# A change to a kernel

A Trainium2 kernel in raw Bass. Each change is traced through the code before it is run; then its result is given, and at the end why.

## The inputs

From the reference program:

~~~python
D_MODEL = 2048
BATCH = 1
SEQ = 256
DEPTH = 1
D_MIX = D_MODEL
D_RWKV = D_MIX // 2
RWKV_HEAD = 64
RWKV_HEADS = D_RWKV // RWKV_HEAD
D_POOL = D_MIX - D_RWKV
POOL_WINDOWS = (2, 4, 8, 16)
N_POOL_GROUPS = len(POOL_WINDOWS)
POOL_GROUP = D_POOL // N_POOL_GROUPS
DECAY_LORA = max(32, int(round(1.8 * D_RWKV ** 0.5 / 32)) * 32)
AAA_LORA = max(32, int(round(1.8 * D_RWKV ** 0.5 / 32)) * 32)
GATE_LORA = max(32, int(round(0.6 * D_RWKV ** 0.8 / 32)) * 32)
RWKV_SPLITS = (D_RWKV, 2 * D_RWKV, 3 * D_RWKV, 3 * D_RWKV + DECAY_LORA, 3 * D_RWKV + DECAY_LORA + AAA_LORA)
N_RWKV_COLS = 3 * D_RWKV + DECAY_LORA + AAA_LORA + GATE_LORA
D_IN = N_RWKV_COLS + D_POOL
D_FF = ((8 * D_MODEL // 3 + 255) // 256) * 256
CONV_WIDTH = 3
N_MOD = 6
RMS_EPS = 1e-6
GN_EPS = 64e-5
L2_EPS = 1e-12
D_CONV = D_MODEL // 2
N_HEADS = 16
N_KV_HEADS = 4
HEAD_DIM = 64
D_ATTN = N_HEADS * HEAD_DIM
D_KV = N_KV_HEADS * HEAD_DIM
WINDOW = 128
BLOCK = 128
ROPE_THETA = 10000.0
EPS = 1e-6
def setup_inputs(seed=0):
    out = dict(first_inputs(seed))
    for name, value in second_inputs(seed + 1).items():
        if name != "x":
            out[name + "_2"] = value
    return out
def setup_inputs(seed=0):
    import zlib
    import numpy as np
    out = dict(_drawn_inputs(seed))
    spreads = {}
    factors = {'a0': 3.887,
     'ln_x_w': 3.633,
     'ln_x_b': 8.0,
     'pool_b': 8.0,
     'conv_b': 7.147,
     'norm_mix_g_2': 2.962,
     'b_gate_2': 8.0,
     'sink_logits_2': 64.0,
     'norm_ffn_g_2': 14.03,
     'ffn_conv_b_2': 13.757,
     'norm_final_g_2': 7.875}
    for name, (base, spread) in spreads.items():
        noise = np.random.default_rng([zlib.crc32(name.encode()), seed]).standard_normal(out[name].shape)
        drawn = base * np.exp(spread * noise) if base else spread * noise
        out[name] = jnp.asarray(drawn.astype(out[name].dtype))
    for name, factor in factors.items():
        out[name] = (out[name] * factor).astype(out[name].dtype)
    return out
~~~

## The kernel

This version passes the check below. Parts that the changes do not touch are left out, as marked.

~~~python
from contextlib import ExitStack
import concourse.bass as bass
from concourse import mybir
ALU = mybir.AluOpType
ACT = mybir.ActivationFunctionType
AX = mybir.AxisListType
F32 = mybir.dt.float32
F32R = mybir.dt.float32r
P = 128
T = 256
DM = 2048
KT = DM // P
HEAD = 64
# ... lines 14 to 20 left out
CH = 64
CHUNK = 2048
HALF = CHUNK // 2
RING = 4
DKT = 15
NGROUP = 4
NQ = 16
NKV = 4
RMS_EPS = 1e-6
GN_EPS = 64e-5
L2_EPS = 1e-12
# ... lines 32 to 35 left out
SEGMENTS = 5
# ... lines 37 to 93 left out
N_CRES = 386
# ... lines 95 to 111 left out
    return HALF_STEPS.index(n) if n in HALF_STEPS else None
# ... lines 113 to 122 left out
FOUR_ORDER = {"wout": (0, 1, 2, 3, 8, 9, 10, 11, 12, 13, 14, 15, 4, 5, 6, 7), "up1": range(KT), "qkv": range(KT), "up2": range(KT)}
def blocks_program(nc, stream, x_in, param_in, lora_in, pool_w_in, pool_inv_in, res_in, wkv_in, att_in, out):
    with ExitStack() as ctx:
        def sb(name, shape, dt=F32):
            return ctx.enter_context(nc.sbuf_tensor(name, shape, dt))
        def sem(name):
            return ctx.enter_context(nc.semaphore(name))
# ... lines 130 to 134 left out
        x = sb("x", [P, KT, T])
        par = sb("par", [P, N_PARAM])
        res = sb("res", [P, N_CRES])
        mod = sb("mod", [P, 6, KT])
        gs = sb("gs", [P, 2, KT])
        om_mu = sb("om_mu", [P, 27])
        om_ka = sb("om_ka", [P, NR])
        pbs = sb("pbs", [P, NR])
# ... lines 143 to 149 stand in the diff
        joined = sb("joined", [P, 2, T])
        small = sb("small", [P, 32])
# ... lines 152 to 181 left out
        zmat = rec("zmat", [P, 8, CH])
# ... lines 183 to 193 left out
        t2 = rec("t2", [P, 2, T])
        dc = rec("dc", [P, 2, 4])
        cw = rec("cw", [P, N_CWKV])
        kk, bv, t1 = yb[:, 0:2], yb[:, 2:4], ft[:, :]
# ... lines 198 to 205 left out
        qkv = att("qkv", [P, 12, T])
# ... lines 207 to 213 left out
        prob = att("prob", [P, 2, 2, T])
        catt = att("catt", [P, N_CATT])
# ... lines 216 to 221 stand in the diff
        rms_eps = res[:, 384:385]
        gn_eps = res[:, 385:386]
        prodmask = cw[:, 0:256]
        eye = cw[:, 640:704]
        scanmask = cw[:, 704:960]
        cos, sin = catt[:, 0:256], catt[:, 256:512]
# ... lines 228 to 233 stand in the diff
        lora_loaded, wkv_loaded = sem("lora_loaded"), sem("wkv_loaded")
        pool_loaded, att_loaded = sem("pool_loaded"), sem("att_loaded")
        out_stored = sem("out_stored")
        hi_ready, lo_ready, half_used, tile_sum = sem("hi_ready"), sem("lo_ready"), sem("half_used"), sem("tile_sum")
        token_shifted, tapped, opened, gate_ready = sem("token_shifted"), sem("tapped"), sem("opened"), sem("gate_ready")
        ada_used, ada_copied, ada_turned, mod_ready = sem("ada_used"), sem("ada_copied"), sem("ada_turned"), sem("mod_ready")
        crep_ready, derived = sem("crep_ready"), sem("derived")
        sq_ready, ssq_ready, stat_ready, std_ready = sem("sq_ready"), sem("ssq_ready"), sem("stat_ready"), sem("std_ready")
        normed, ahi_ready, a_ready = sem("normed"), sem("ahi_ready"), sem("a_ready")
        xnew = sem("xnew")
        scaled, gated, silu_ready = sem("scaled"), sem("gated"), sem("silu_ready")
# ... lines 245 to 250 stand in the diff
        bonus_in, bonus_sum, bonus_added, prep_done = sem("bonus_in"), sem("bonus_sum"), sem("bonus_added"), sem("prep_done")
        products, products_masked, turned, tok_ready = sem("products"), sem("products_masked"), sem("turned"), sem("tok_ready")
        level_ready, level_z, level_zs, level_t, level_done = (
            sem("level_ready"), sem("level_z"), sem("level_zs"), sem("level_t"), sem("level_done"))
        wide_zero, widened, r_mm, r_ready, u_mm, u_ready = sem("wide_zero"), sem("widened"), sem("r_mm"), sem("r_ready"), sem("u_mm"), sem("u_ready")
        s_mm, s_ready, y_mm, y_ready = sem("s_mm"), sem("s_ready"), sem("y_mm"), sem("y_ready")
        mean_sum, centred, var_in, var_sum, gn_std, gn_out, mixed = (
            sem("mean_sum"), sem("centred"), sem("var_in"), sem("var_sum"), sem("gn_std"), sem("gn_out"), sem("mixed"))
        pool_z, pool_mm, pool_out = sem("pool_z"), sem("pool_mm"), sem("pool_out")
        rot_mm, roped, vt_mm, vt_ready = sem("rot_mm"), sem("roped"), sem("vt_mm"), sem("vt_ready")
        score_mm, masked, shifted, expd, divided = sem("score_mm"), sem("masked"), sem("shifted"), sem("expd"), sem("divided")
        av_mm, av_ready = sem("av_mm"), sem("av_ready")
        kk_half, kk_raw, normed_y, convolved = sem("kk_half"), sem("kk_raw"), sem("normed_y"), sem("convolved")
        yahi_ready, ya_ready, merged = sem("yahi_ready"), sem("ya_ready"), sem("merged")
        pt_mm, pt_ready, o_mm, oahi_ready, oa_ready = sem("pt_mm"), sem("pt_ready"), sem("o_mm"), sem("oahi_ready"), sem("oa_ready")
# ... lines 266 to 280 left out
        def pcol(name, n, count=1):
            return par[:, bass.ds(PCOL[name] + n, count)] if not isinstance(n, int) else par[:, PCOL[name] + n:PCOL[name] + n + count]
        def one(t, n):
            if isinstance(n, int):
                return t[:, n]
            return t[:, bass.ds(n, 1)].rearrange("p o n -> p (o n)")
        def col(t, n):
            return t[:, n:n + 1] if isinstance(n, int) else t[:, bass.ds(n, 1)]
        def flat(t):
            return t.rearrange("p a b -> p (a b)")
# ... lines 291 to 293 left out
        SUMS = ["x0", "x1", "x2", "x4", "x5"]
# ... lines 295 to 298 left out
            def link(ins):
                now["n"] += 1
                ins.then_inc(counter, 1)
                eng.wait_ge(counter, now["n"] + now["per"] * now["i"])
# ... lines 303 to 371 left out
        def _(pe):
# ... lines 373 to 376 left out
            def blocks_product(k, t, blocks, pair, starts, stops, ready=None):
                for n, (b, kt) in enumerate(blocks):
# ... lines 379 to 381 left out
                    last = n == len(blocks) - 1
# ... lines 383 to 409 left out
            def ada_chunk(r, n):
                kt = n % KT
# ... lines 412 to 414 left out
                src = raw[:, r % RING].rearrange("p k n -> p (k n)")
                for g in range(4):
                    mm = nc.tensor.matmul(ada[32 * g:32 * g + 32, :], crep[:, kt], src[:, 512 * g:512 * g + 512],
                                          start=kt == 0, stop=kt == KT - 1, tile_position=(0, 32 * g))
                mm.then_inc(ada_used, 1)
            def ada_turn(n):
                pe.wait_ge(ada_copied, n + 1)
                for b in range(4):
                    mm = nc.tensor.transpose(aux[:, b * P:(b + 1) * P], ada_row[:, b * P:(b + 1) * P], ident)
                mm.then_inc(ada_turned, 1)
# ... lines 425 to 440 stand in the diff
                for kt in range(KT):
                    ada_chunk(KT * v + kt, KT * v + kt)
                if v == 0:
                    ada_turn(0)
                else:
                    pe.wait_ge(mod_ready, 1)
# ... lines 447 to 452 stand in the diff
                if j >= 2:
                    pe.wait_ge(lora_out, 4 * (j - 2) + 4)
                for w, rows in enumerate((slice(0, LORA), slice(LORA, P))):
# ... lines 456 to 460 left out
            def lora_gate(j):
                pe.wait_ge(lora_out, 12 if j < 2 else 16)
                for p in range(2):
                    d = (2 * j + p) * P
                    dst = work[j % 4][:, p * T:(p + 1) * T]
# ... lines 466 to 469 left out
            def hold(signal, value):
                pe.wait_ge(signal, value)
                pe.sem_inc(pe_held, 1)
            def products_step(g):
                hold(prep_done, g + 1)
                for m in range(8):
                    q, p, hh = m // 4, m // 2 % 2, m % 2
                    rows = slice(64 * q, 64 * q + 64)
                    for e in range(2):
                        c = 2 * hh + e
                        for w in range(2):
                            dst = work[m // 2][64 * e:64 * e + 64, (m % 2) * 256 + w * 128:(m % 2) * 256 + w * 128 + 128]
                            mm = nc.tensor.matmul(dst, bk[rows, p, w, c * CH:(c + 1) * CH],
                                                  ar[rows, p, c].rearrange("p a t -> p (a t)"), start=True, stop=True,
                                                  tile_position=(64 * q, 64 * e))
                    if m % 2 == 1:
                        mm.then_inc(products, 1)
            def turn_step(g):
                pe.wait_ge(products_masked, 4 * g + 4)
                hold(token_shifted, LORA_CHUNKS + 6 + 6 * g)
                for n in range(12):
                    ph, w = n // 3, n % 3
                    p, hh = ph // 2, ph % 2
                    cols = slice(hh * P, hh * P + P)
                    src = vraw[:, p, cols] if w == 2 else bk[:, p, w, cols]
# ... lines 495 to 529 left out
            def av_step(g):
                hold(level_done, 6 * g + 1)
                for c in range(4):
                    e, heads = rows_of(c)
                    for m, p, q, ph in heads:
                        at = ((c // 2) * 4 + 2 * p + q) * CH
                        mm = nc.tensor.matmul(work[3][e:e + 64, at:at + CH], nb[e:e + 64, m, 2],
                                              tok[e:e + 64, ph, 2, 64 * q:64 * q + 64], start=True, stop=True,
                                              tile_position=(e, e))
                mm.then_inc(av_mm, 1)
            def r_step(g, c):
# ... lines 541 to 547 left out
            def u_step(g, c):
# ... lines 549 to 554 left out
                for m, p, q, ph in heads:
                    at = (2 * p + q) * CH
                    src = av[e:e + 64, 0, 2 * p + q] if c == 0 else rs[e:e + 64, 2 * p + q]
# ... lines 558 to 560 left out
            def s_step(g, c):
                hold(u_ready, 4 * g + c + 1)
                e, heads = rows_of(c)
                for keys, values, pair in ((1, None, 0), (0, us, 0), (1, None, 1), (0, us, 1)):
                    for m, p, q, ph in heads[2 * pair:2 * pair + 2]:
                        cols = slice(64 * q, 64 * q + 64)
# ... lines 567 to 570 left out
            def y_step(g, c):
# ... lines 572 to 577 left out
                for p in range(2):
# ... lines 579 to 581 left out
                    for values in (None, us):
                        for m, _, q, ph in heads[2 * p:2 * p + 2]:
                            rows = slice(64 * q, 64 * q + 64)
                            dst = work[3][rows, p * T + c * CH:p * T + (c + 1) * CH]
                            lhs = tok[e:e + 64, ph, 2, rows] if values is None else values[e:e + 64, 2 * p + q]
                            mm = nc.tensor.matmul(dst, lhs, nb[e:e + 64, m, 3 if values is None else 1],
                                                  start=values is None and c == 0, stop=values is not None,
                                                  tile_position=(e, 64 * q))
                mm.then_inc(y_mm, 1)
            def head_sum(src):
                return nc.tensor.matmul(aux[:, :], headones, flat(src[:, :]), start=True, stop=True)
            def mean_step(g):
                pe.wait_ge(y_ready, g + 1)
# ... lines 595 to 618 stand in the diff
                        12: (mean_step, ())}
                states = {(7, 1): 0, (9, 0): 1, (10, 1): 2}
                for part, steps in ((0, first), (1, then)):
# ... lines 622 to 624 left out
                    if part == 0 and n in between:
# ... lines 626 to 644 left out
            def opening():
                for n in range(16):
# ... lines 647 to 652 left out
                    if 5 <= n <= 8:
                        lora_gate(n - 5)
# ... lines 655 to 660 stand in the diff
                pe.wait_ge(pool_z, j + 1)
                if j == 0:
# ... lines 663 to 670 left out
            def segment(s):
                last = s == SEGMENTS - 1
                for n in range(16):
                    steps = recurrence_step(n, s - 1)
                    for part in range(2):
                        for q in quarters(s, n, part):
                            quarter(s, q)
                        if part == 1 and n % 2 == 0 and not last:
# ... lines 679 to 684 stand in the diff
                    if n == 7 and not last:
                        kk_step(s)
                    if n == 14 and not last:
                        bonus_step(s)
                    if 13 <= n and last:
# ... lines 690 to 711 left out
                with pe.Fori(0, 4) as i:
                    body(i)
# ... lines 714 to 725 stand in the diff
            loop("cvb", 12, 2, None)
            pe.wait_ge(att_loaded, 16)
            pe.wait_ge(tile_sum, FIRST_TILE["cvb"])
            for p in range(2):
                mm = nc.tensor.matmul(work[0][:, p * T:(p + 1) * T], rot, qkv[:, 8 + p], start=True, stop=True)
# ... lines 731 to 736 left out
            def attend(n, i, kv):
                j = 4 * kv + i
                if n == 0:
                    pe.wait_ge(roped, j + 2)
                    nc.tensor.matmul(work[0][:, 0:T], rot, one(qkv, 4 * kv + i), start=True, stop=True).then_inc(rot_mm, 1)
# ... lines 742 to 780 left out
            with pe.Fori(0, 4) as i:
                for n in range(8):
                    k = 2 * FIRST_CHUNK["ao"] + n
                    t = FIRST_TILE["ao"] + n
                    tile_wait(t, i, 8)
                    pair = ya2 if n % 2 == 0 else oa2
# ... lines 787 to 798 stand in the diff
            def cut_hi(k, i=0, dh=0, dr=0):
                if isinstance(i, int) and k + dh * i >= 2 * N_WEIGHT_CHUNKS:
# ... lines 801 to 808 left out
                cut_hi(2 * FIRST_CHUNK[phase] + n + 3, i, 2 * body, body if dr is None else dr)
            def done(phase, n, i, body):
# ... lines 811 to 817 stand in the diff
                    act.wait_ge(half_used, READ_BEFORE[fill])
                def four(i):
                    for q in range(4):
                        act.wait_ge(normed, 16 * (f if f == 0 else f - 1 if f < 4 else f - 2) + q + 1 + 4 * i)
                        if shift is None:
                            nc.scalar.activation(one(ahi, 4 * i + q), yb[:, q], ACT.Copy).then_inc(ahi_ready, 1)
                        else:
                            nc.scalar.activation(one(ahi, 4 * i + q), yb[:, q], ACT.Identity, bias=col(mod[:, shift], 4 * i + q))\
# ... lines 826 to 834 left out
            def square(name, ct, i, step, source):
# ... lines 836 to 838 left out
                nc.scalar.activation(ft[:, ct % 2], source, ACT.Square).then_inc(sq_ready, 1)
# ... lines 840 to 870 left out
            def lora_decay(j):
                act.wait_ge(lora_mm, j + 1)
                for w, (dst, bias) in enumerate(((mix, "w0"), (aa, "a0"))):
                    for p in range(2):
                        nc.scalar.activation(dst[:, 2 * j + p], work[2 * (j % 2) + w][:, p * T:(p + 1) * T], ACT.Sigmoid,
                                             bias=pcol(bias, 2 * j + p)).then_inc(lora_out, 1)
            def shifted_tile(s, m):
# ... lines 878 to 881 left out
                dst = (kraw, rraw, vraw)[m // 2][:, m % 2]
# ... lines 883 to 909 left out
            def variance_in(g):
                act.wait_ge(centred, g + 1)
# ... lines 912 to 918 stand in the diff
                    nc.scalar.activation(t2[:, p], t2[:, p], ACT.Identity, scale=pcol("ln_w", p + 2 * g), bias=pcol("ln_b", p + 2 * g))\
                        .then_inc(normed_y, 1)
            def decay_out(i):
                act.wait_ge(cumulated, i + 1)
                nc.scalar.activation(flat(ep[:]), flat(en[:]), ACT.Exp, scale=-EXP_HALF).then_inc(decays, 1)
                nc.scalar.activation(flat(ea[:]), flat(ea[:]), ACT.Exp, scale=-EXP_HALF).then_inc(decays, 1)
                act.wait_ge(decays, 2 + 3 * i)
                nc.scalar.activation(flat(en[:]), flat(en[:]), ACT.Exp, scale=EXP_HALF).then_inc(decays, 1)
            def square_keys(i):
                act.wait_ge(kk_raw, i + 1)
# ... lines 929 to 935 stand in the diff
                    return
# ... lines 937 to 939 left out
            def pool_outputs(j):
                act.wait_ge(pool_mm, j + 1)
                for d in range(2):
                    nc.scalar.activation(mix[:, NR + 2 * j + d], work[j % 3][:, d * T:(d + 1) * T], ACT.Identity,
                                         scale=pcol("pool_scale", 2 * j + d), bias=pbs[:, 2 * j + d:2 * j + d + 1])\
# ... lines 945 to 947 left out
            def segment(s):
                g, last = s - 1, s == SEGMENTS - 1
# ... lines 950 to 1021 left out
            def up(phase, conv, bias, tap, which):
                def tap_tile(j, i):
                    act.wait_ge(tile_sum, FIRST_TILE[phase] + j + 1 + 4 * i)
                    nc.scalar.activation(yb[:, j], joined[:, j % 2], ACT.Identity, scale=pcol(conv, 3 * j + tap + 12 * i),
                                         bias=pcol(bias, j + 4 * i)).then_inc(scaled, 1)
# ... lines 1027 to 1084 left out
            residual("wout", "x1", True)
            std("x1")
            fill_hi("h2", 3, "up1")
            up("up1", "conv_w", "conv_b", 2, 0)
# ... lines 1089 to 1095 stand in the diff
                lead("qkv", n, 0, 0)
            with act.Fori(0, 2) as i:
                for n in range(24):
                    lead("cvb", n, i, 12)
                    if n % 6 == 5:
                        act.wait_ge(opened, n // 6 + 1 + 4 * i)
                        nc.scalar.activation(one(yahi, n // 6 + 4 * i), ft[:, (n // 6) % 2], ACT.Copy).then_inc(yahi_ready, 1)
            act.wait_ge(vt_mm, 1)
            nc.scalar.activation(flat(vtok[:]), work[1][:, :], ACT.Copy).then_inc(vt_ready, 1)
            def attend(n, i, kv):
                j = 4 * kv + i
                if n == 2:
                    act.wait_ge(shifted, 2 * j + 1)
                    for e in range(2):
                        for b in range(2):
                            nc.scalar.activation(prob[:, e, b], prob[:, e, b], ACT.Exp, bias=small[:, 4 + 2 * e + b:5 + 2 * e + b],
                                                 accum_out=small[:, 12 + 2 * e + b:13 + 2 * e + b]).then_inc(expd, 1)
                    act.wait_ge(shifted, 2 * j + 2)
                    nc.scalar.activation(small[:, 8:12], small[:, 8:12], ACT.Exp).then_inc(expd, 1)
# ... lines 1115 to 1124 left out
            for kv in range(2):
                def body(i, kv=kv):
                    for n in range(8):
                        cut_hi(2 * FIRST_CHUNK["gates"] + 32 * kv + n + 3, i, 8, 4)
                        if n % 2 == 1:
                            j = 16 * kv + n // 2
                            act.wait_ge(tile_sum, FIRST_TILE["gates"] + j + 1 + 4 * i)
                            nc.scalar.activation(one(gates, j + 4 * i), one(gates, j + 4 * i), ACT.Sigmoid,
                                                 bias=pcol("b_gate", j + 4 * i)).then_inc(gate_ready, 1)
# ... lines 1134 to 1151 left out
            for q in range(1, 4, 2):
                act.wait_ge(xnew, KT + q + 1)
                act.dma_start(out[:, 4 * q:4 * q + 4], x[:, 4 * q:4 * q + 4]).then_inc(out_stored, 16)
        @block.vector
        def _(dve):
# ... lines 1157 to 1168 left out
            def join(dst, phase, j, i=0, per=0, four=False):
# ... lines 1170 to 1172 left out
                    dve.wait_ge(half_used, 2 * FIRST_CHUNK[phase] + (j + 1) * HALVES[phase] + HALVES[phase] * per * i)
                halves = tile_bank((phase, j) if four else FIRST_TILE[phase] + j).rearrange("p (h t) -> p t h", h=2)
# ... lines 1175 to 1188 stand in the diff
                    dve.wait_ge(ahi_ready, 16 * f + q + 1 + 4 * i)
                    nc.vector.scalar_tensor_tensor(out=one(alo, q + 4 * i), in0=yb[:, q],
                                                   scalar=0.0 if shift is None else col(mod[:, shift], q + 4 * i),
                                                   in1=one(ahi, q + 4 * i).bitcast(F32), op0=ALU.add, op1=ALU.subtract)\
                        .then_inc(a_ready, 1)
                def four(i):
                    normed_tile(0, i)
                    normed_tile(1, i)
                    for q in range(4):
                        if q < 2:
                            normed_tile(q + 2, i)
                        low_tile(q, i)
                four(0)
                if phase is None:
                    with dve.Fori(1, 4) as i:
                        four(i)
                else:
                    lead(phase, 0, 0, 0)
                    for i in range(1, 4):
                        four(i)
                        for n in {1: (1,), 2: (2, 3), 3: (4, 5, 6, 7)}[i]:
                            lead(phase, n, 0, 0)
# ... lines 1211 to 1215 left out
            def mod_columns(n):
                dve.wait_ge(ada_turned, n + 1)
                src = aux[:, :].rearrange("p (b g r) -> p g b r", b=4, g=4)[:, :, :, 0]
                dst = mod[:, n].rearrange("p (g b) -> p g b", g=4)
                bias = pcol("b_ada", KT * n, KT).rearrange("p (g b) -> p g b", g=4)
# ... lines 1221 to 1241 left out
            def preparation(n, i):
                late = 1 if i else 0
                if n == 1:
# ... lines 1245 to 1247 left out
                    for p in range(2):
                        ins = nc.vector.tensor_tensor_scan(en[:, p], scanmask, one(mix, p + 2 * i), 0.0, ALU.mult, ALU.add)
                        link(ins)
                    nc.vector.tensor_tensor(ea[:], en[:], kept(mix, 2 * i), ALU.subtract).then_inc(cumulated, 1)
                if n == 4 + 2 * late:
                    dve.wait_ge(token_shifted, LORA_CHUNKS + 2 + 6 * i)
                    nc.vector.tensor_scalar(kk[:, 0], kraw[:, 0], pcol("k_k", 2 * i), None, ALU.mult).then_inc(kk_half, 1)
                    dve.wait_ge(kk_half, i + 1)
# ... lines 1256 to 1264 stand in the diff
                    for p in range(2):
                        link(nc.vector.tensor_scalar(t1[:, p], one(aa, p + 2 * i), pcol("k_a", p + 2 * i), col(om_ka, p + 2 * i),
# ... lines 1267 to 1272 stand in the diff
                    link(nc.vector.tensor_tensor(bk[:, :, 0], bk[:, :, 0], en[:], ALU.mult))
                if n == 10 + late:
                    link(nc.vector.scalar_tensor_tensor(out=t1[:, 0], in0=rraw[:, 0], scalar=pcol("r_k", 2 * i), in1=t1[:, 0],
                                                        op0=ALU.mult, op1=ALU.mult))
                    nc.vector.scalar_tensor_tensor(out=t1[:, 1], in0=rraw[:, 1], scalar=pcol("r_k", 2 * i + 1), in1=t1[:, 1],
# ... lines 1278 to 1286 left out
            def bonus_value(i):
                dve.wait_ge(bonus_sum, i + 1)
                dve.wait_ge(token_shifted, LORA_CHUNKS + 6 + 6 * i)
                nc.vector.tensor_tensor(bv, aux[:, :].rearrange("p (a t) -> p a t", a=2), vraw[:], ALU.mult).then_inc(bonus_added, 1)
# ... lines 1291 to 1344 left out
            def y_out(g):
                dve.wait_ge(y_mm, 4 * g + 4)
                nc.vector.tensor_copy(flat(t2[:]), work[3][:, :]).then_inc(y_ready, 1)
            def centre(g):
                dve.wait_ge(mean_sum, g + 1)
                nc.vector.scalar_tensor_tensor(out=flat(t2[:]), in0=aux[:, :], scalar=-1.0 / HEAD, in1=flat(t2[:]), op0=ALU.mult,
# ... lines 1351 to 1358 stand in the diff
                nc.vector.tensor_tensor(kept(mix, 2 * g), t2[:], kept(g_sb, 2 * g), ALU.mult).then_inc(mixed, 1)
            def recurrence(n, g):
# ... lines 1361 to 1388 left out
                    centre(g)
# ... lines 1390 to 1395 stand in the diff
                pooled = m - 6 if s == 0 else m + 2
# ... lines 1397 to 1407 left out
            def segment(s):
                last = s == SEGMENTS - 1
# ... lines 1410 to 1452 left out
            def residual_tile(phase, j, i, scale):
                t = FIRST_TILE[phase] + j
                dst = one(x, j + 4 * i)
# ... lines 1456 to 1554 left out
            def down(phase, scale):
                def body(i):
                    for j in range(4):
# ... lines 1558 to 1560 left out
                        residual_tile(phase, j, i, scale)
                with dve.Fori(0, 3) as i:
                    enter(i, 0, 4)
                    body(i)
# ... lines 1565 to 1571 stand in the diff
            fill_lo("h2", lambda n: col(gs[:, 1], n), 3, phase="up1")
            up("up1", "conv_w", ((1, 1), (0, 2)), 0)
            nc.vector.memset(eps_sum, RMS_EPS).then_inc(derived, 1)
            nc.vector.memset(eps_twice, RMS_EPS * RMS_EPS).then_inc(derived, 1)
            link(nc.vector.tensor_tensor(gs[:, 0], pcol("norm_f_g", 0, KT), pcol("norm_mix_g", 0, KT), ALU.mult))
            dve.wait_ge(derived, 5)
# ... lines 1578 to 1586 stand in the diff
                    for j in (2 * n - 16, 2 * n - 15):
                        join(qkv[:, j], "qkv", j, four=True)
                if n % 2 == 1:
                    join(qkv[:, n // 2], "qkv", n // 2)
                scaled_x("norm_f_g", n - 8)
            with dve.Fori(0, 2) as i:
                enter(i, 0, 12)
                for n in range(24):
# ... lines 1595 to 1600 left out
                    if n % 6 == 3:
# ... lines 1602 to 1606 left out
                        nc.vector.scalar_tensor_tensor(out=yb[:, 2, 0:T - 1], in0=yb[:, 1, 1:T], scalar=pcol("conv_a_w", cvj + 2),
                                                       in1=yb[:, 2, 0:T - 1], op0=ALU.mult, op1=ALU.add).then_inc(convolved, 1)
# ... lines 1609 to 1677 left out
            with dve.Fori(0, 4) as i:
                enter(i, 0, 8)
                for n in range(8):
# ... lines 1681 to 1683 left out
                    part = (n // 2) % 2
# ... lines 1685 to 1688 left out
                    if n % 2 == 1:
                        nc.vector.tensor_tensor(ft[:, part], yb[:, 2 * part], yb[:, 2 * part + 1], ALU.add).then_inc(merged, 1)
                        dve.wait_ge(ahi_ready, 16 * FILLS.index("gmix") + n // 2 + 1 + 4 * i)
                        nc.vector.tensor_tensor(one(alo, ct), ft[:, part], one(ahi, ct).bitcast(F32), ALU.subtract).then_inc(a_ready, 1)
                leave(0, 4)
            residual("mix", None)
            reciprocal_std("x4")
            fill_lo("u2", lambda n: pcol("norm_ffn_g", n), None, phase="up2")
            up("up2", "conv2_w", ((0, 1), (2, -1)), 1)
            down("down2", None)
            reciprocal_std("x5")
# ... lines 1700 to 1706 stand in the diff
            def sum_squares(name):
                s = SUMS.index(name)
                if s:
                    pool.wait_ge(stat_ready, s)
                if name == "x2":
                    link(nc.gpsimd.memset(wssq[:], 0.0))
                nc.gpsimd.memset(ssq[:], 0.0).then_inc(ssq_ready, 1)
                def add(q, i):
                    pool.wait_ge(sq_ready, 16 * s + q + 1 + 2 * i)
# ... lines 1716 to 1718 left out
                    nc.gpsimd.tensor_tensor(ssq[:], ssq[:], ft[:, q], ALU.add).then_inc(ssq_ready, 1)
# ... lines 1720 to 1741 left out
            for j in range(NPOOL):
# ... lines 1743 to 1746 left out
                src, dst = pad_a, pad_b
                for level in range(j + 1):
                    step = 1 << level
                    link(nc.gpsimd.tensor_tensor(dst[:, :, 16:16 + T], src[:, :, 16:16 + T], src[:, :, 16 - step:16 + T - step], ALU.add))
                    src, dst = dst, src
# ... lines 1752 to 1771 left out
        part = t[:, :, DKT * c:DKT * c + DKT]
# ... lines 1773 to 1783 left out
    res = np.concatenate([np.eye(128), np.ones((128, 128)), p // 64 == j // 64, np.full((128, 1), RMS_EPS),
                          np.full((128, 1), GN_EPS)], 1).astype(f)
# ... lines 1786 to 1814 left out
    ada = a["w_ada"][0].reshape(KT, 128, 6, DM).transpose(2, 0, 1, 3).reshape(6 * KT, 128, DM)
    order = [h for j in range(NR) for h in ((j, j + 4) if j < 4 else (j + 4, j + 8))]
    cols = np.concatenate([np.arange(64 * h, 64 * h + 64) for h in order])
# ... lines 1818 to 1869 left out
    res, wkv, att, inv = _constants()
# ... lines 1871 to 1881 left out
~~~

## The check

Each version is built for the chip and then run in the instruction-level simulator with its race detector on. The run must end, and the outputs must be finite and agree with the reference within bounds. A version can fail by a data race, a semaphore race, a deadlock, NaN or inf, wrong values, a read of memory that it has not written, or a refusal by the build. The simulator fills memory that was never written with NaN and refuses most reads of bytes that still belong to an earlier tile. The race detector takes semaphore waits and drains, with what follows from them, as order. Queue order serves between TensorE's matmuls and transposes, except in the row-tile case below; on another engine it does not order a compute instruction's write after an earlier compute instruction's read, whatever the distance. It also counts as data races, when nothing orders them, two engines on one PSUM bank and 32-partition quadrant, reads included; two matmuls from different row tiles of one tiling mode into one bank and quadrant; and two Pool instructions in which different Q7 cores both read or both write the same 16 partitions, the cores being counted from each operand's start partition. A wait on an engine's compute instruction covers its earlier compute instructions. Most reads of SBUF or PSUM bytes last written under another tensor's name are refused, padding included.

## Change 1, to the kernel above

~~~diff
--- before.py
+++ after.py
@@ -143,7 +143,6 @@
         crep = sb("crep", [P, KT, 32])
         ada_row = sb("ada_row", [P, 512])
         ssq = sb("ssq", [P, T])
-        rstd = sb("rstd", [P, T])
         wssq = sb("wssq", [P, T])
         yb = sb("yb", [P, 4, T])
         ft = sb("ft", [P, 2, T])
@@ -216,6 +215,8 @@
         pt = yb
         eps_sum = joined[:, 0, 0:P]
         eps_twice = small[:, 24:25]
+        row_norm, twice_norm, key_cols, group_cols = small[:, 26:28], small[:, 28:30], small[:, 0:8], small[:, 8:16]
+        head_pair = res[:, 256:384].rearrange("p (h d) -> p h d", h=2)[:, :, 0]
         ident = res[:, 0:128]
         ones = res[:, 128:256]
         headones = res[:, 256:384]
@@ -228,6 +229,7 @@
         rot, band = catt[:, 512:640], catt[:, 640:1152]
         bank = [ctx.enter_context(nc.psum_tensor(f"bank{n}", [P, 512], F32)) for n in range(8)]
         aux, ada = bank[2], bank[3]
+        rstd, rstd_twice = aux[:, T:2 * T], ada[:, T:2 * T]
         work = bank[4:8]
         raw_full = [sem(f"raw_full{n}") for n in range(RING)]
         x_loaded, par_loaded, res_loaded = sem("x_loaded"), sem("par_loaded"), sem("res_loaded")
@@ -245,6 +247,9 @@
         ffhi_ready, ff_ready = sem("ffhi_ready"), sem("ff_ready")
         dve_chain, pool_chain = sem("dve_chain"), sem("pool_chain")
         twice_ready, twice_std, constants, weighed = sem("twice_ready"), sem("twice_std"), sem("constants"), sem("weighed")
+        kk_cols, kk_wide, kk_scaled = sem("kk_cols"), sem("kk_wide"), sem("kk_scaled")
+        gn_cols, gn_wide = sem("gn_cols"), sem("gn_wide")
+        rows_ready, rows_wide, twice_rows, twice_wide = sem("rows_ready"), sem("rows_wide"), sem("twice_rows"), sem("twice_wide")
         pe_held, pool_held = sem("pe_held"), sem("pool_held")
         lora_act, lora_mm, lora_out = sem("lora_act"), sem("lora_mm"), sem("lora_out")
         cumulated, decays, kk_sq, kk_sum, kk_norm = sem("cumulated"), sem("decays"), sem("kk_sq"), sem("kk_sum"), sem("kk_norm")
@@ -425,16 +430,28 @@
             def stat(name):
                 n = SUMS.index(name)
                 pe.wait_ge(ssq_ready, 16 * (n + 1))
+                def token_sums(dst, terms):
+                    for b in range(2):
+                        for t, (src, column) in enumerate(terms):
+                            mm = nc.tensor.matmul(dst[:, b:b + 1], src[:, b * P:(b + 1) * P], column, start=t == 0,
+                                                  stop=t == len(terms) - 1)
+                    return mm
+                one_col, eps_col = ones[:, 0:1], eps_sum[:, 0:1]
+                pe.wait_ge(sq_ready, 16 * (n + 1))
                 if name == "x2":
                     pe.wait_ge(constants, 1)
-                    nc.tensor.matmul(ada[:, 0:T], ones, wssq[:], start=True, stop=False)
-                    nc.tensor.matmul(ada[:, 0:T], eps_sum, ssq[:], start=False, stop=False)
-                    pe.wait_ge(sq_ready, 16 * (n + 1))
-                    nc.tensor.matmul(ada[:, 0:T], ones, yb[:, 1], start=False, stop=False)
-                    nc.tensor.matmul(ada[:, 0:T], eps_sum, ft[:, 1], start=False, stop=True).then_inc(twice_ready, 1)
-                nc.tensor.matmul(aux[:, 0:T], ones, ssq[:], start=True, stop=False)
-                pe.wait_ge(sq_ready, 16 * (n + 1))
-                nc.tensor.matmul(aux[:, 0:T], ones, ft[:, 1], start=False, stop=True).then_inc(stat_ready, 1)
+                    token_sums(ada, ((wssq, one_col), (ssq, eps_col), (yb[:, 1], one_col), (ft[:, 1], eps_col))).then_inc(twice_ready, 1)
+                token_sums(aux, ((ssq, one_col), (ft[:, 1], one_col))).then_inc(stat_ready, 1)
+            def spread(dst, cols, signal):
+                for b in range(2):
+                    mm = nc.tensor.matmul(dst[:, b * P:(b + 1) * P], cols[:, b:b + 1].to_broadcast([P, P]), ident, start=True, stop=True)
+                mm.then_inc(signal, 1)
+            def spread_norm(name):
+                if name == "x2":
+                    pe.wait_ge(twice_rows, 1)
+                    spread(rstd_twice, twice_norm, twice_wide)
+                pe.wait_ge(rows_ready, SUMS.index(name) + 1)
+                spread(rstd, row_norm, rows_wide)
             pe.wait_ge(res_loaded, 16)
             pe.wait_ge(crep_ready, 1)
             for v in range(2):
@@ -447,6 +464,7 @@
                     ada_turn(1)
             pe.wait_ge(mod_ready, 2)
             stat("x0")
+            spread_norm("x0")
             for n in range(2 * LORA_CHUNKS):
                 full_half("lora", n, 0, 0, "h1")
             def lora_decay(j):
@@ -595,24 +613,41 @@
                 if g == NGROUP - 1:
                     pe.wait_ge(mod_ready, 6)
                 else:
-                    pe.wait_ge(kk_norm, g + 2)
+                    pe.wait_ge(kk_scaled, g + 2)
                 head_sum(t2).then_inc(mean_sum, 1)
+            def head_columns(src):
+                for j in range(4):
+                    mm = nc.tensor.matmul(aux[:, 2 * j:2 * j + 2], src[:, j * P:(j + 1) * P], head_pair, start=True, stop=True)
+                return mm
+            def spread_heads(cols):
+                for j in range(4):
+                    for h in range(2):
+                        mm = nc.tensor.matmul(aux[HEAD * h:HEAD * h + HEAD, j * P:(j + 1) * P],
+                                              cols[:, 2 * j + h:2 * j + h + 1].to_broadcast([P, HEAD]), ident,
+                                              start=True, stop=True, tile_position=(0, HEAD * h))
+                return mm
             def var_step(g):
                 pe.wait_ge(var_in, g + 1)
-                head_sum(zmat).then_inc(var_sum, 1)
+                head_columns(flat(zmat[:])).then_inc(var_sum, 1)
+            def var_spread(g):
+                pe.wait_ge(gn_cols, g + 1)
+                spread_heads(group_cols).then_inc(gn_wide, 1)
+            def kk_spread(i):
+                pe.wait_ge(kk_cols, i + 1)
+                spread_heads(key_cols).then_inc(kk_wide, 1)
             def kk_step(i):
                 pe.wait_ge(kk_sq, i + 1)
                 pe.wait_ge(mod_ready, i + 2)
-                head_sum(t2).then_inc(kk_sum, 1)
+                head_columns(flat(t2[:])).then_inc(kk_sum, 1)
             def bonus_step(i):
                 pe.wait_ge(bonus_in, i + 1)
                 if i:
-                    pe.wait_ge(gn_std, i)
+                    pe.wait_ge(gn_out, i)
                 head_sum(t1).then_inc(bonus_sum, 1)
             def recurrence_step(n, g):
                 first = {0: (products_step, ()), 1: (z_step, (0,)), 2: (t_step, (1,)), 3: (t_step, (2,)),
                          4: (t_step, (3,)), 5: (t_step, (4,)), 6: (t_step, (5,)), 7: (u_step, (0,)),
-                         8: (r_step, (1,)), 10: (u_step, (2,)), 11: (r_step, (3,)), 13: (var_step, ())}
+                         8: (r_step, (1,)), 10: (u_step, (2,)), 11: (r_step, (3,)), 13: (var_step, ()), 14: (var_spread, ())}
                 between = {3: av_step}
                 then = {0: (turn_step, ()), 1: (z_step, (1,)), 2: (z_step, (2,)), 3: (z_step, (3,)), 4: (z_step, (4,)),
                         5: (z_step, (5,)), 8: (u_step, (1,)), 9: (r_step, (2,)), 11: (u_step, (3,)),
@@ -655,6 +690,8 @@
                     ada_chunk(ADA_PLACE[n], ADA0 + n)
                     if n == 6:
                         kk_step(0)
+                    if n == 8:
+                        kk_spread(0)
                     if n == 14:
                         bonus_step(0)
             def pool_step(j):
@@ -679,6 +716,8 @@
                             for a in (n, n + 1):
                                 ada_chunk(ADA_PLACE[KT * s + a], ADA0 + KT * s + a)
                         next(steps)
+                        if n == 10 and part == 0 and not last:
+                            kk_spread(s)
                     if n == 2:
                         pe.wait_ge(bonus_added, s)
                         ada_turn(s + 1)
@@ -714,12 +753,14 @@
             first_four("wout", "mixed")
             loop("wout", 4, 4, None, 1)
             stat("x1")
+            spread_norm("x1")
             first_four("up1", "h2")
             for n in range(8):
                 full_half("up1", n, 1, 4, free=n < 4)
             loop("up1", 4, 22, None, 2)
             down("down1", 0)
             stat("x2")
+            spread_norm("x2")
             first_four("qkv", "u1")
             for n in range(8, 24):
                 full_half("qkv", n, 0, 0, free=n < 12)
@@ -787,12 +828,14 @@
                     product(k, i, 8, t, [(b, b) for b in range(8)], pair, True, True)
             loop("mix", 4, 4, "gmix")
             stat("x4")
+            spread_norm("x4")
             first_four("up2", "u2")
             for n in range(8):
                 full_half("up2", n, 1, 4, free=n < 4)
             loop("up2", 4, 22, None, 2)
             down("down2", 1)
             stat("x5")
+            spread_norm("x5")
         SCALED = {"lora": 0, "wkv": 3, "up1": 3 + 6 * NGROUP, "up2": 3 + 6 * NGROUP + 2 * NF}
         @block.scalar
         def _(act):
@@ -811,7 +854,7 @@
                 act.wait_ge(half_used, 2 * FIRST_CHUNK[phase] + n + 1 + 2 * body * i)
             def std(name):
                 act.wait_ge(stat_ready, SUMS.index(name) + 1)
-                nc.scalar.activation(rstd[:], aux[:, 0:T], ACT.Sqrt, bias=rms_eps, scale=1.0 / DM).then_inc(std_ready, 1)
+                nc.scalar.activation(row_norm, aux[:, 0:2], ACT.Sqrt, bias=rms_eps, scale=1.0 / DM).then_inc(std_ready, 1)
             def fill_hi(fill, shift, phase=None):
                 f = FILLS.index(fill)
                 if READ_BEFORE[fill]:
@@ -912,7 +955,7 @@
                 nc.scalar.activation(flat(zmat[:]), flat(t2[:]), ACT.Square).then_inc(var_in, 1)
             def group_std(g):
                 act.wait_ge(var_sum, g + 1)
-                nc.scalar.activation(flat(zmat[:]), aux[:, :], ACT.Sqrt, bias=gn_eps, scale=1.0 / HEAD).then_inc(gn_std, 1)
+                nc.scalar.activation(group_cols, aux[:, 0:8], ACT.Sqrt, bias=gn_eps, scale=1.0 / HEAD).then_inc(gn_std, 1)
             def group_affine(g):
                 act.wait_ge(gn_out, 1 + g)
                 for p in range(2):
@@ -929,7 +972,7 @@
                 nc.scalar.activation(flat(t2[:]), flat(kk), ACT.Square).then_inc(kk_sq, 1)
             def key_norm(i):
                 act.wait_ge(kk_sum, i + 1)
-                nc.scalar.activation(flat(t2[:]), aux[:, :], ACT.Sqrt).then_inc(kk_norm, 1)
+                nc.scalar.activation(key_cols, aux[:, 0:8], ACT.Sqrt).then_inc(kk_norm, 1)
             def high_parts(s, n):
                 h = half_started(s, n)
                 if h is None or (h % 2 and s and s < SEGMENTS - 1):
@@ -1089,7 +1132,7 @@
             down("down1", "x2")
             act.dma_start(catt[:], att_in).then_inc(att_loaded, 16)
             act.wait_ge(twice_ready, 1)
-            nc.scalar.activation(wssq[:], ada[:, 0:T], ACT.Sqrt, bias=eps_twice, scale=1.0 / DM).then_inc(twice_std, 1)
+            nc.scalar.activation(twice_norm, ada[:, 0:2], ACT.Sqrt, bias=eps_twice, scale=1.0 / DM).then_inc(twice_std, 1)
             std("x2")
             fill_hi("u1", None, "qkv")
             for n in range(8, 24):
@@ -1175,14 +1218,15 @@
                 nc.vector.tensor_reduce(dst, halves, AX.X, ALU.add).then_inc(tile_sum, 1)
             def reciprocal_std(name):
                 dve.wait_ge(std_ready, SUMS.index(name) + 1)
-                link(nc.vector.reciprocal(rstd[:], rstd[:]))
+                nc.vector.reciprocal(row_norm, row_norm).then_inc(rows_ready, 1)
+                dve.wait_ge(rows_wide, SUMS.index(name) + 1)
             def fill_lo(fill, scale, shift, rstd=rstd, phase=None):
                 f = FILLS.index(fill)
                 u = f if f == 0 else f - 1 if f < 4 else f - 2
                 def normed_tile(q, i):
                     if not (isinstance(i, int) and i == 0):
                         dve.wait_ge(a_ready, 16 * f + q + 1 + 4 * i - 4)
-                    nc.vector.scalar_tensor_tensor(out=yb[:, q], in0=one(x, q + 4 * i), scalar=scale(q + 4 * i), in1=rstd[:],
+                    nc.vector.scalar_tensor_tensor(out=yb[:, q], in0=one(x, q + 4 * i), scalar=scale(q + 4 * i), in1=rstd,
                                                    op0=ALU.mult, op1=ALU.mult).then_inc(normed, 1)
                 def low_tile(q, i):
                     dve.wait_ge(normed, 16 * u + q + 1 + 4 * i)
@@ -1256,9 +1300,8 @@
                     nc.vector.tensor_scalar(kk[:, 1], kraw[:, 1], pcol("k_k", 2 * i + 1), None, ALU.mult).then_inc(kk_raw, 1)
                 if n == 7 + 2 * late:
                     dve.wait_ge(kk_norm, i + 1)
-                    link(nc.vector.tensor_scalar(t2[:], t2[:], L2_EPS, None, ALU.max))
-                    link(nc.vector.reciprocal(t2[:], t2[:]))
-                    link(nc.vector.tensor_tensor(kk, kk, t2[:], ALU.mult))
+                    link(nc.vector.tensor_scalar(key_cols, key_cols, L2_EPS, None, ALU.max))
+                    nc.vector.reciprocal(key_cols, key_cols).then_inc(kk_cols, 1)
                 if n == 8:
                     if i == 0:
                         dve.wait_ge(lora_out, 16)
@@ -1267,6 +1310,9 @@
                                                      ALU.mult, ALU.add))
                     link(nc.vector.tensor_tensor(t1, t1, kraw[:], ALU.mult))
                 if n == 9 + late:
+                    dve.wait_ge(kk_wide, i + 1)
+                    nc.vector.tensor_tensor(kk, kk, aux[:, :].rearrange("p (a t) -> p a t", a=2), ALU.mult).then_inc(kk_scaled, 1)
+                    dve.wait_ge(kk_scaled, i + 1)
                     dve.wait_ge(decays, 3 * i + 3)
                     link(nc.vector.tensor_tensor(bk[:, :, 1], t1, en[:], ALU.mult))
                     link(nc.vector.tensor_tensor(bk[:, :, 0], kk, kept(aa, 2 * i), ALU.mult))
@@ -1351,8 +1397,10 @@
                                                op1=ALU.add).then_inc(centred, 1)
             def normalise(g):
                 dve.wait_ge(gn_std, g + 1)
-                link(nc.vector.reciprocal(zmat[:], zmat[:]))
-                nc.vector.tensor_tensor(flat(t2[:]), flat(t2[:]), flat(zmat[:]), ALU.mult).then_inc(gn_out, 1)
+                nc.vector.reciprocal(group_cols, group_cols).then_inc(gn_cols, 1)
+            def scale_group(g):
+                dve.wait_ge(gn_wide, g + 1)
+                nc.vector.tensor_tensor(flat(t2[:]), flat(t2[:]), aux[:, :], ALU.mult).then_inc(gn_out, 1)
             def finish_group(g):
                 dve.wait_ge(normed_y, 2 * g + 2)
                 link(nc.vector.tensor_tensor(t2[:], t2[:], bv, ALU.add))
@@ -1390,6 +1438,8 @@
                 if n == 13:
                     normalise(g)
                 if n == 14:
+                    scale_group(g)
+                if n == (14 if g == NGROUP - 1 else 15):
                     finish_group(g)
             def joined_tile(s, m):
                 t = FIRST_TILE["wkv"] + wkv_tile(s, m)
@@ -1565,7 +1615,7 @@
                     leave(0, 3)
                 body(3)
             def scaled_x(name, kt):
-                nc.vector.scalar_tensor_tensor(out=x[:, kt], in0=x[:, kt], scalar=pcol(name, kt), in1=rstd[:],
+                nc.vector.scalar_tensor_tensor(out=x[:, kt], in0=x[:, kt], scalar=pcol(name, kt), in1=rstd,
                                                op0=ALU.mult, op1=ALU.mult).then_inc(xnew, 1)
             residual("wout", 2, True)
             reciprocal_std("x1")
@@ -1578,9 +1628,12 @@
             dve.sem_inc(constants, 1)
             down("down1", 5)
             dve.wait_ge(twice_std, 1)
-            link(nc.vector.reciprocal(wssq[:], wssq[:]))
-            fill_lo("u1", lambda n: col(gs[:, 0], n), None, wssq, "qkv")
-            reciprocal_std("x2")
+            nc.vector.reciprocal(twice_norm, twice_norm).then_inc(twice_rows, 1)
+            dve.wait_ge(std_ready, SUMS.index("x2") + 1)
+            nc.vector.reciprocal(row_norm, row_norm).then_inc(rows_ready, 1)
+            dve.wait_ge(twice_wide, 1)
+            fill_lo("u1", lambda n: col(gs[:, 0], n), None, rstd_twice, "qkv")
+            dve.wait_ge(rows_wide, SUMS.index("x2") + 1)
             for n in range(8, 24):
                 lead("qkv", n, 0, 0)
                 if n < 10:
@@ -1700,7 +1753,7 @@
             dve.wait_ge(weighed, KT)
             for q in range(4):
                 nc.vector.tensor_tensor(x[:, 4 * q:4 * q + 4], x[:, 4 * q:4 * q + 4],
-                                        rstd[:].unsqueeze(1).to_broadcast([P, 4, T]), ALU.mult).then_inc(xnew, 1)
+                                        rstd.unsqueeze(1).to_broadcast([P, 4, T]), ALU.mult).then_inc(xnew, 1)
         @block.gpsimd
         def _(pool):
             link, enter, leave = make_chain(pool, pool_chain)
~~~

### Trace

1. The hunks in order.
   - SBUF `rstd` [128,256] is removed. `row_norm` (small 26:28), `twice_norm` (28:30), `key_cols` (0:8), `group_cols` (8:16) and `head_pair` are named.
   - `rstd` becomes bank 2 columns 256:512 and `rstd_twice` becomes bank 3 columns 256:512. Nine semaphores are added.
   - PE `stat` sums into columns 0:2, and `spread_norm` is added after each stat.
   - `mean_step` waits `kk_scaled`. `head_columns`, `spread_heads`, `var_spread` and `kk_spread` are added. `bonus_step` waits `gn_out`.
   - `kk_spread(0)` goes at opening n=8, and `kk_spread(s)` at n=10 part 0.
   - The ACT square roots shrink to 2 or 8 columns.
   - DVE gets column reciprocals, a PSUM operand in the scalings, and `scale_group` at n=14. `finish_group` moves to 15 except in the last group. The x2 sequence and the final multiply change.

2. Is `token_sums` the right sum? With `src[:, b*P:(b+1)*P]` stationary (K = channel, M = token) and `column` moving, the output is [token, 1]. For x2 the four terms are 1·wssq, eps·ssq, 1·yb[:,1] and eps·ft[:,1], which match the removed four matmuls. Group b=0 closes before b=1's `start` clears the bank's bits. The Trainium skill's PSUM page says that only bits are cleared, so column 0 keeps its data. `sq_ready >= 16*(n+1)` now precedes all reads of `ft[:, 1]` and `yb[:, 1]`.

3. Does `spread` give rstd per token on every partition? out[m,n] = sum_k cols[k,b]·ident[k,n] = cols[n,b], so for b=0,1 it fills 256 columns. The moving operand is 128 wide and the output is fp32 inside one bank. The stationary operand has a zero step along the free dimension while partitions still come from dim 0, so it is an ordinary operand.

4. `head_pair` takes columns 256 and 320 of `res`, that is columns 0 and 64 of the `p // 64 == j // 64` block: ones on partitions 0-63 and on 64-127. `head_columns` writes aux[:, 2j:2j+2] for j=0..3, with j = 2·pair + token block, because flat t2 is (a t). `spread_heads` takes column 2j+h to partitions 64h..64h+63 and columns 128j..128j+127. For j=3, h=1 it reads column 7, the last of the eight. The output start partition 64h agrees with `tile_position=(0, HEAD * h)`. All use row tile 0, so no two row tiles meet in the bank. `flat(zmat[:])` is 8·64 = 512 wide, as needed.

5. x0 order on bank 2: PE sums → `stat_ready` 1 → ACT reads aux[:,0:2], `std_ready` → DVE reciprocal, `rows_ready` 1 → PE spread, `rows_wide` 1 → DVE reads. Every handover is a wait. PE next writes bank 2 in `kk_step(0)` after `kk_sq >= 1`. That follows DVE's `kk_raw`, which is later in DVE's stream than the h1 fill.

6. x1 and x4 have the same chain. `row_norm` is rewritten by ACT only after a later `stat_ready`, and PE issued the previous spread before that. Could `first_four` write bank 2 or 3 while DVE reads rstd? Its body and `tile_bank` are left out.

7. x2: PE gives `twice_ready`, then `stat_ready` 3 (SUMS index 2, plus one). ACT does `twice_std`, then std. DVE does `twice_rows`, then `rows_ready` 3, then waits `twice_wide`. PE waits `twice_rows`, spreads into bank 3, waits `rows_ready` 3 and spreads into bank 2. Is there a cycle? DVE gives both signals before its first wait on a spread, so none. ACT has read ada[:,0:2] before `twice_rows` and aux[:,0:2] before `rows_ready`. `scaled_x` reads bank 2 after `rows_wide` 3. The printed attention matmuls come later and use `work`; the other lines are left out.

8. Keys, i=0: `kk_step(0)` is at PE n=6, DVE columns at n=7, `kk_spread(0)` at n=8, and DVE waits `kk_wide` at preparation n=9. The next bank 2 write, `bonus_step(0)`, waits `bonus_in` 1, which DVE gives after `kk_scaled`. Closed.

9. Keys, s=1..3: `kk_step(s)` is at PE n=7, columns at DVE n=9, and PE spreads after part 0 of n=10. DVE at n=10 waits `kk_wide >= s+1`. Could DVE stop before something that PE's n=10 part 0 needs, namely `u_step` 2? Who gives `r_ready` and the order inside DVE's `segment` are left out, so this stays open. `mean_step(g)` at n=12 waits `kk_scaled >= g+2` = s+1, so bank 2 is free by then.
   `key_cols` is rewritten by ACT after `kk_sum` i+2, which PE issues after `kk_spread(i)`. The `link` for the maximum precedes the reciprocal, and `kk_scaled` is waited on before kk is read.

10. Group norm: `mean_sum` → DVE centre → ACT square (`var_in`) → PE n=13 `var_step` → ACT `gn_std` → DVE n=13 reciprocal (`gn_cols`) → PE n=14 part 0 `var_spread` → DVE n=14 `scale_group` (`gn_out`). PE's `bonus_step` stands after `var_spread` and waits `gn_out >= i`; for i=1 that is group 0's. So it overwrites bank 2 only after the multiply. No cycle shows in this chain. ACT's `group_affine` now waits on something one step later; its place is left out.

11. `finish_group` at n=15 reads `bv` and t2. Could `bonus_value(s)` overwrite `bv` first? Its call is left out. It waits for the v tiles (`LORA_CHUNKS + 6 + 6 * i`), and PE asks for `bonus_added >= s` only at n=2 of the next segment, which fits a place after n=15. For t2, ACT's next square waits `kk_raw`, which DVE gives at n=6 of the next segment, after `finish_group`.

12. In the group norm zmat now has one reader, PE's `var_step`. Later ACT and DVE work follows `var_sum` or `gn_std`. In t2 the key squares are read by PE before `kk_sum`, and DVE's `y_out` comes after its wait on `kk_norm`.

13. Operand rules: each DVE multiply has one PSUM input (x with rstd, kk with aux, t2 with aux), within the PSUM page's limit of one. Outputs are fp32 in SBUF. PE reads only `small`, `res` and other SBUF tensors. `small` has 32 columns and 30 is the highest end used; `eps_twice` at 24 is untouched. Attention's use of columns 4-16 begins long after the last spread. SBUF shrinks.

14. Weighing: no fault follows from the printed lines. The riskiest new access is `scale_group` against the next bank 2 write, closed by `pe.wait_ge(gn_out, i)`. The remaining risks are the left-out placement of `bonus_value` and the order of DVE work at n=10. The forecast is a pass.

Verdict before the run: it passes the check (chance of passing: 76 in 100).

### Result

The version passed the check. It also gave the right result on a Trainium2 chip.

## Why change 1 passed

A near version deadlocked:

~~~text
DeadlockException: Deadlock detected!
simulate(): machine quiescent with 44 timeline(s) still parked — deadlock:
  core 0 I-11596: parked on SemWait { wait: SyncWait { sync_type: semaphore, id: 146, ant_name: Some("kk_wide"), wait_mode: sem_ge_imm, wait_value: Some(1), wait_reg: None }, receive_overhead_ns: 7 }
  core 0 I-1209: parked on SemWait { wait: SyncWait { sync_type: semaphore, id: 113, ant_name: Some("lo_ready"), wait_mode: sem_ge_imm, wait_value: Some(19), wait_reg: None }, receive_overhead_ns: 29 }
~~~

From that version to this one:

~~~diff
--- before.py
+++ after.py
@@ -691,4 +691,6 @@
                     if n == 6:
                         kk_step(0)
+                    if n == 8:
+                        kk_spread(0)
                     if n == 14:
                         bonus_step(0)
@@ -715,4 +717,6 @@
                                 ada_chunk(ADA_PLACE[KT * s + a], ADA0 + KT * s + a)
                         next(steps)
+                        if n == 10 and part == 0 and not last:
+                            kk_spread(s)
                     if n == 2:
                         pe.wait_ge(bonus_added, s)
~~~

The new scaling `nc.vector.tensor_tensor(kk, kk, aux[:, :]...)` reads inverse norms that TensorE must spread over bank 2, and DVE blocks on `dve.wait_ge(kk_wide, i + 1)` first. The only increment of `kk_wide` is in `spread_heads(key_cols).then_inc(kk_wide, 1)`, inside `kk_spread`. The calls `kk_spread(0)` after `if n == 8:` and `kk_spread(s)` after `if n == 10 and part == 0 and not last:` keep the handover complete.

The near version defines `kk_spread` but lacks both calls. Its message shows one wait on `kk_wide` with `wait_value: Some(1)`. That is i=0, the wait the opening call serves. The other wait shown, of 44 parked timelines, is `lo_ready` at 19. Its producer and waiter are not printed; likely TensorE waits for low halves that the stopped DVE no longer supplies. With only the first call restored, the wait for `kk_wide` 2 in segment 1 would have no producer either (not run).

Placement matters too. DVE gives `kk_cols` at n=7 (9 when late), before it waits for `kk_wide` at n=9 (10 when late), and within one group no wait on `kk_wide` precedes `kk_cols`. In the looped trips bank 2 is then protected by `pe.wait_ge(kk_scaled, g + 2)`; in the first trip it is protected by `pe.wait_ge(bonus_in, i + 1)`. The deciding rule comes from the code and the message: a semaphore wait needs an increment that is issued and reachable.

The trace in hindsight. The forecast was right. Steps 8 and 9 decided it, tracing `kk_cols`, `kk_spread`, `kk_wide` and `kk_scaled` at the right values. The last step named `pe.wait_ge(gn_out, i)` as the riskiest; the near version broke at the key spread instead.

Step 13 is false in "begins long after the last spread": `spread_norm("x4")` and `spread_norm("x5")` follow attention. What holds is that the last head spread precedes it, and the later ones read `small[:, 26:28]`, outside columns 4 to 15.

Steps 6, 7, 9, 10, 11 and 12 leaned partly on left-out lines; the printed lines do not show that `zmat` has only one reader. The pass settles for the simulator the doubts on DVE's order at n=10, `bonus_value`'s place and `group_affine`'s place; the chip result was right as well.

To carry over. When a change sends a value from the Vector engine to TensorE and back through PSUM, find the call that issues the increment for every new wait, for the first trip and for the looped ones. Then check that its own inputs are signalled before the consumer blocks.
